# A change to a kernel

A Trainium2 kernel in Tile for eight cores. Each change is traced through the code before it is run; then its result is given, and at the end why.

## The inputs

From the reference program:

~~~python
D_MODEL = 2048
BATCH = 1
SEQ = 256
DEPTH = 2
MLA_HEADS = 8
MLA_Q_LORA = 512
MLA_KV_LORA = 512
MLA_NOPE = 128
MLA_ROPE = 64
MLA_V = 128
MLA_QK = MLA_NOPE + MLA_ROPE
MLSTM_HEADS = 4
MLSTM_DK = 128
MLSTM_DV = 256
MLSTM_CHUNK = 128
CONV_WIDTH = 4
FORGET_BIAS = 3.0
DIL_HEADS = 16
DIL_HEAD_DIM = 128
DIL_PATTERNS = ((128, 1), (512, 4), (2048, 16))
DIL_BLOCK = 128
Q_BLOCK = 128
D_FF = 4 * D_MODEL
ROPE_THETA = 10000.0
NORM_EPS = 1e-6
N_EVEN = (DEPTH + 1) // 2
N_ODD = DEPTH // 2
EVEN_SPLIT_SIZES = (MLA_Q_LORA, MLA_KV_LORA, MLA_ROPE, 2 * MLSTM_HEADS * MLSTM_DK,
                    MLSTM_HEADS * MLSTM_DV, MLSTM_HEADS, MLSTM_HEADS, MLSTM_HEADS * MLSTM_DV)
EVEN_IN = sum(EVEN_SPLIT_SIZES)
EVEN_MIX = MLA_HEADS * MLA_V + MLSTM_HEADS * MLSTM_DV
ODD_MIX = DIL_HEADS * DIL_HEAD_DIM
kernel_name = 'hybrid_mla_mlstm_dilated_trunk'
_drawn_inputs = setup_float32
def setup_float32(seed: int = 0) -> dict:
    key = jax.random.key(0)
    ks = jax.random.split(key, 18)
    f32 = jnp.float32
    res = (2 * DEPTH) ** -0.5
    def dense(k, shape, fan_in, gain=1.0):
        return jax.random.normal(k, shape, f32) * (gain * fan_in ** -0.5)
    def norm_gain(k, shape):
        return 1.0 + 0.05 * jax.random.normal(k, shape, f32)
    return {
        'x': jax.random.normal(ks[0], (BATCH, SEQ, D_MODEL), f32),
        'norm_mix': norm_gain(ks[1], (DEPTH, D_MODEL)),
        'norm_mlp': norm_gain(ks[2], (DEPTH, D_MODEL)),
        'ev_w_in': dense(ks[3], (N_EVEN, D_MODEL, EVEN_IN), D_MODEL),
        'mla_q_norm': norm_gain(ks[4], (N_EVEN, MLA_Q_LORA)),
        'mla_w_uq': dense(ks[5], (N_EVEN, MLA_Q_LORA, MLA_HEADS * MLA_QK), MLA_Q_LORA),
        'mla_kv_norm': norm_gain(ks[6], (N_EVEN, MLA_KV_LORA)),
        'mla_w_ukv': dense(ks[7], (N_EVEN, MLA_KV_LORA, MLA_HEADS * (MLA_NOPE + MLA_V)), MLA_KV_LORA),
        'mlstm_conv_w': dense(ks[8], (N_EVEN, CONV_WIDTH, 2 * MLSTM_HEADS * MLSTM_DK), CONV_WIDTH),
        'mlstm_conv_b': 0.01 * jax.random.normal(ks[9], (N_EVEN, 2 * MLSTM_HEADS * MLSTM_DK), f32),
        'mlstm_b_i': 0.1 * jax.random.normal(ks[10], (N_EVEN, MLSTM_HEADS), f32),
        'mlstm_b_f': FORGET_BIAS + 0.1 * jax.random.normal(ks[11], (N_EVEN, MLSTM_HEADS), f32),
        'ev_w_out': dense(ks[12], (N_EVEN, EVEN_MIX, D_MODEL), EVEN_MIX, res),
        'od_w_qkv': dense(ks[13], (N_ODD, D_MODEL, 3 * ODD_MIX), D_MODEL),
        'od_w_out': dense(ks[14], (N_ODD, ODD_MIX, D_MODEL), ODD_MIX, res),
        'mlp_w1': dense(ks[15], (DEPTH, D_MODEL, D_FF), D_MODEL),
        'mlp_w2': dense(ks[16], (DEPTH, D_FF, D_MODEL), D_FF, res),
        'norm_final': norm_gain(ks[17], (D_MODEL,)),
    }
def setup_float32(seed=0):
    import zlib
    import numpy as np
    out = dict(_drawn_inputs(seed))
    spreads = {}
    factors = {'norm_mix': 4.209,
     'mla_q_norm': 8.0,
     'mla_kv_norm': 8.0,
     'mlstm_conv_b': 200.0,
     'mlstm_b_i': 24.712,
     'mlstm_b_f': 64.0}
    for name, (base, spread) in spreads.items():
        noise = np.random.default_rng([zlib.crc32(name.encode()), seed]).standard_normal(out[name].shape)
        drawn = base * np.exp(spread * noise) if base else spread * noise
        out[name] = __import__('jax').numpy.asarray(drawn.astype(out[name].dtype))
    for name, factor in factors.items():
        out[name] = (out[name] * factor).astype(out[name].dtype)
    return out
def setup_inputs():
    return {k: jnp.asarray(v).astype(jnp.bfloat16) for k, v in setup_float32(0).items()}
~~~

## The kernel

This version passes the check below.

~~~python
import numpy as np
import concourse.bass as bass
from concourse import mybir
BF = mybir.dt.bfloat16
F32 = mybir.dt.float32
F32R = mybir.dt.float32r
AF = mybir.ActivationFunctionType
OP = mybir.AluOpType
AX = mybir.AxisListType
GROUPS = [list(range(8))]
EPS = 1e-6
NEG = -1e30
def input_shard_spec():
    ax = ("core_a", "core_b", "hbm")
    return {
        "mla_w_uq": (None, None, ax),
        "mla_w_ukv": (None, None, ax),
        "ev_w_out": (None, None, ax),
        "od_w_out": (None, None, ax),
        "mlp_w1": (None, None, ax),
        "mlp_w2": (None, ax, None),
    }
def _tables():
    pos = np.arange(256, dtype=np.float32)
    def cs(d):
        half = d // 2
        inv = 10000.0 ** (-np.arange(half, dtype=np.float32) * 2.0 / d)
        ang = pos[:, None] * inv[None, :].astype(np.float32)
        return np.cos(ang), np.sin(ang)
    c32, s32 = cs(64)
    c64, s64 = cs(128)
    cols = []
    for c, s in ((c32, s32), (c64, s64)):
        for h in range(2):
            r = slice(h * 128, h * 128 + 128)
            cols += [c[r], s[r]]
    i = np.arange(128)[:, None]
    j = np.arange(128)[None, :]
    d = i - j
    cnt_diag = (d >= 0) * 1.0 + ((d >= 0) & (d % 4 == 0)) + ((d >= 0) & (d % 16 == 0))
    d2 = d + 128
    cnt_off = (d2 <= 128) * 1.0 + (d2 % 4 == 0) + (d2 % 16 == 0)
    sc = float(np.sqrt(128.0))
    def lg(c):
        return np.where(c > 0, np.log(np.maximum(c, 1e-9)) * sc, NEG)
    cols += [lg(cnt_off), lg(cnt_diag)]
    return np.ascontiguousarray(np.concatenate(cols, axis=1).astype(np.float32))
class Weights:
    def __init__(self, srcs):
        self.srcs, self.chunks, self.ids, self.arrival, self.uses = srcs, [], [], None, 2
    def tile(self, k, o, n=128):
        return self.chunks[k // 8][:, (k % 8) * 256 + o:(k % 8) * 256 + o + n]
class Plan:
    def __init__(self, slots):
        self.now, self.cost, self.dma = 11.0, 0.0, 10.0
        self.slots, self.count, self.free = slots, 0, set()
        self.procs, self.events, self.loads, self.emit_load = [], {}, [], None
    def spawn(self, gen, prio):
        self.procs.append([gen, self.now, prio, None])
    def fire(self, name):
        self.events[name] = self.now + self.cost
    def release(self, ids):
        self.free.update(ids)
    def used(self, w):
        w.uses -= 1
        if w.uses == 0:
            self.release(w.ids)
    def pump(self):
        while self.loads:
            w = self.loads[0]
            n = len(w.srcs)
            if any(i >= 0 and i not in self.free for i in range(self.count - self.slots, self.count - self.slots + n)):
                return
            w.ids = list(range(self.count, self.count + n))
            self.count += n
            self.emit_load(w)
            self.dma = max(self.dma, self.now) + 1.6 * n
            w.arrival = self.dma + 2.0
            self.loads.pop(0)
    def _ready(self, p):
        need = p[3]
        if need is None:
            return p[1]
        if isinstance(need, Weights):
            return None if need.arrival is None else max(p[1], need.arrival)
        if all(e in self.events for e in need):
            return max([p[1]] + [self.events[e] for e in need])
        return None
    def run(self):
        self.pump()
        while self.procs:
            cand = [(r, p) for p in self.procs for r in [self._ready(p)] if r is not None]
            assert cand, "no process can run"
            if min(r for r, _ in cand) > self.now:
                self.now = min(r for r, _ in cand)
            p = min((q for q in cand if q[0] <= self.now), key=lambda q: (q[1][2], q[0]))[1]
            self.cost = 0.0
            try:
                lat, prio, need = next(p[0])
                self.now += self.cost
                p[1], p[3] = self.now + lat, need
                p[2] = p[2] if prio is None else prio
            except StopIteration:
                self.now += self.cost
                self.procs.remove(p)
            self.pump()
def kernel(tc, ins, outs):
    nc = tc.nc
    SYNC = mybir.DependencyInfo(mybir.DependencyClass.Sync, mybir.DependencyReason.DATA)
    pid = nc.sync.partition_id()
    hd = pid // 2
    out = outs[0]
    tab = nc.inline_tensor(_tables())
    from contextlib import ExitStack
    with ExitStack() as es:
        cst = es.enter_context(tc.sbuf_pool(name="cst", bufs=1))
        wp = es.enter_context(tc.sbuf_pool(name="wp", bufs=1))
        act = es.enter_context(tc.sbuf_pool(name="act", bufs=2))
        pp = es.enter_context(tc.psum_pool(name="pp", bufs=4))
        plan = Plan(24)
        recent = []
        def wdma(o, i, cost=1.5):
            ins_ = nc.sync.dma_start(out=o, in_=i)
            acc_ = 0.0
            for prev, c_ in reversed(recent):
                if acc_ >= 2.4:
                    tc.add_manual_dep(ins_.ins, prev.ins.name, SYNC, reason="pace weight loads")
                    break
                acc_ += c_
            recent.append((ins_, cost))
            return ins_
        def chunk():
            return wp.tile([128, 2048], BF, name="wch", tag="wch", bufs=plan.slots)
        x = ins["x"][0]
        win = ins["ev_w_in"][0]
        pa_ = nc.scalar.partition_id()
        pg_ = nc.gpsimd.partition_id()
        pv_ = nc.vector.partition_id()
        c256 = bass.ds(pid * 256, 256)
        c256a = bass.ds(pa_ * 256, 256)
        c256g = bass.ds(pg_ * 256, 256)
        def wcols(off, n):
            return win[:, bass.ds(off, n)].rearrange("(k p) n -> p k n", p=128)
        def k16(t):
            return t[:].rearrange("p (k n) -> p k n", k=16)
        def rows(ap):
            return ap.rearrange("o (k p) -> (o k) p", p=128)
        xn = [chunk() for h in range(2)]
        wA_ = [chunk() for _ in range(5)]
        wA = [k16(t) for t in wA_]
        G0 = cst.tile([24, 128], BF, name="G0")
        G = cst.tile([18, 128], BF, name="G")
        wkg = cst.tile([128, 16, 72], BF, name="wkg")
        T = cst.tile([128, 640], F32, name="T")
        wuq = cst.tile([128, 4, 192], BF, name="wuq")
        wukv = cst.tile([128, 4, 256], BF, name="wukv")
        xs = cst.tile([128, 2, 256], BF, name="xs")
        bif = cst.tile([128, 8], BF, name="bif")
        nc.scalar.dma_start(out=G0[0:16, :], in_=rows(ins["norm_mix"][0:1, :]))
        nc.scalar.dma_start(out=G0[16:20, :], in_=rows(ins["mla_q_norm"][0:1, :]))
        nc.scalar.dma_start(out=G0[20:24, :], in_=rows(ins["mla_kv_norm"][0:1, :]))
        wdma(xn[0][:], x[0:128, :])
        wact = cst.tile([128, 1], F32, name="wact")
        wz = cst.tile([128, 512], BF, name="wz")
        nc.vector.memset(wz[:], 0.0)
        nc.scalar.activation(wact[:], wz[:, 0:1], AF.Exp)
        wdma(wA[0], wcols(pid * 128, 128), 2.9)
        wdma(xn[1][:], x[128:256, :])
        wdma(wkg[:, :, 0:64], win[:, 1024:1088].rearrange("(k p) n -> p k n", p=128), 1.4)
        wdma(wkg[:, :, 64:72], win[:, 3136:3144].rearrange("(k p) n -> p k n", p=128), 0.9)
        nc.scalar.dma_start(out=G[8:12, :], in_=ins["mlstm_conv_w"][0, :, bass.ds(pa_ // 2 * 128, 128)])
        nc.scalar.dma_start(out=G[12:16, :], in_=ins["mlstm_conv_w"][0, :, bass.ds(pa_ // 2 * 128 + 512, 128)])
        nc.scalar.dma_start(out=G[16:17, :], in_=ins["mlstm_conv_b"][0:1, bass.ds(pa_ // 2 * 128, 128)])
        nc.scalar.dma_start(out=G[17:18, :], in_=ins["mlstm_conv_b"][0:1, bass.ds(pa_ // 2 * 128 + 512, 128)])
        wdma(wuq[:], ins["mla_w_uq"][0].rearrange("(k p) n -> p k n", p=128), 1.1)
        wdma(wukv[:], ins["mla_w_ukv"][0].rearrange("(k p) n -> p k n", p=128), 0.8)
        wdma(T[:, 0:128], tab[:, 0:128], 0.2)
        wdma(wA[1], wcols(hd * 128 + 1088, 128), 2.9)
        wdma(wA[2], wcols(hd * 128 + 1600, 128), 2.9)
        wdma(wA[4], wcols(pid * 128 + 2112, 128), 2.9)
        wdma(wA[3], wcols(pid * 128 + 3144, 128), 2.9)
        wdma(xs[:], x[:, c256].rearrange("(h t) n -> t h n", t=128), 0.4)
        wdma(T[:, 128:640], tab[:, 128:640], 0.8)
        hT = [k16(chunk()) for h in range(2)]
        plan.count = 9
        plan.dma = 35.0
        def emit_load(w):
            for src in w.srcs:
                t = chunk()
                for j in range(2):
                    wdma(t[:, j * 1024:(j + 1) * 1024].rearrange("p (k n) -> p k n", k=4),
                         src[j * 512:(j + 1) * 512, :].rearrange("(k p) n -> p k n", p=128), 0.8)
                w.chunks.append(t)
        plan.emit_load = emit_load
        def load_cols(src):
            w = Weights([src[i * 1024:(i + 1) * 1024, :] for i in range(src.shape[0] // 1024)])
            plan.loads.append(w)
            return w
        wo0 = load_cols(ins["ev_w_out"][0])
        w1 = [load_cols(ins["mlp_w1"][0][:, j * 256:(j + 1) * 256]) for j in range(4)]
        w2 = [load_cols(ins["mlp_w2"][0][:, j * 256:(j + 1) * 256]) for j in range(8)]
        wq = [load_cols(ins["od_w_qkv"][0][:, bass.ds(pid * 256 + t * 2048, 256)]) for t in range(3)]
        wo1 = load_cols(ins["od_w_out"][0])
        w1b = [load_cols(ins["mlp_w1"][1][:, j * 256:(j + 1) * 256]) for j in range(4)]
        w2b = [load_cols(ins["mlp_w2"][1][:, j * 256:(j + 1) * 256]) for j in range(8)]
        idf = cst.tile([128, 128], F32, name="idf")
        nc.gpsimd.memset(idf[:], 0.0)
        nc.gpsimd.affine_select(out=idf[:], in_=idf[:], compare_op=OP.not_equal, fill=1.0, base=0,
                                pattern=[[-1, 128]], channel_multiplier=1)
        nc.gpsimd.dma_start(out=G[0:2, :], in_=rows(ins["norm_mlp"][0:1, c256g]))
        nc.gpsimd.dma_start(out=G[2:4, :], in_=rows(ins["norm_mix"][1:2, c256g]))
        nc.gpsimd.dma_start(out=G[4:6, :], in_=rows(ins["norm_mlp"][1:2, c256g]))
        nc.gpsimd.dma_start(out=G[6:8, :], in_=ins["norm_final"][c256g].rearrange("(k p) -> k p", p=128))
        nc.gpsimd.dma_start(out=bif[:, 0:4], in_=ins["mlstm_b_i"][0:1, :].to_broadcast([128, 4]))
        nc.gpsimd.dma_start(out=bif[:, 4:8], in_=ins["mlstm_b_f"][0:1, :].to_broadcast([128, 4]))
        idb = cst.tile([128, 128], BF, name="idb")
        nc.vector.tensor_copy(idb[:], idf[:])
        mhalf = cst.tile([128, 2], F32, name="mhalf")
        nc.vector.memset(mhalf[:], -0.5)
        onesf = cst.tile([128, 1], F32, name="onesf")
        nc.vector.memset(onesf[:], 1.0)
        onesb = cst.tile([128, 1], BF, name="onesb")
        nc.vector.memset(onesb[:], 1.0)
        nones = cst.tile([128, 128], F32, name="nones")
        nc.gpsimd.memset(nones[:], -1.0)
        ntriu = cst.tile([128, 128], F32, name="ntriu")
        nc.gpsimd.affine_select(out=ntriu[:], in_=nones[:], compare_op=OP.is_ge, fill=0.0, base=0,
                                pattern=[[1, 128]], channel_multiplier=-1)
        masks = cst.tile([128, 384], BF, name="masks")
        nc.gpsimd.memset(masks[:, 0:128], 0.0)
        nc.gpsimd.affine_select(out=masks[:, 0:128], in_=masks[:, 0:128], compare_op=OP.is_ge, fill=NEG, base=0,
                                pattern=[[-1, 128]], channel_multiplier=1)
        mcaus, moff, mdiag = masks[:, 0:128], masks[:, 128:256], masks[:, 256:384]
        def mla_tab(h):
            return T[:, h * 64:h * 64 + 32], T[:, h * 64 + 32:h * 64 + 64]
        def dil_tab(h):
            return T[:, 128 + h * 128:192 + h * 128], T[:, 192 + h * 128:256 + h * 128]
        def mm(o, lhsT, rhs, start, stop):
            plan.cost += rhs.shape[-1] * 0.52e-3 + {BF: 0.0, F32R: 0.06}.get(rhs.dtype, rhs.shape[-1] * 0.52e-3 + 0.1)
            return nc.tensor.matmul(o, lhsT=lhsT, rhs=rhs, start=start, stop=stop)
        def transpose(o, i, ident):
            plan.cost += i.shape[0] * 0.6e-3
            return nc.tensor.transpose(o, i, ident)
        def acc(name):
            return pp.tile([128, 512], F32, name=name, tag="acc")
        def tps(name):
            return pp.tile([128, 512], F32, name=name, tag="tps")
        def tpsb(name):
            return pp.tile([128, 1024], BF, name=name, tag="tps")
        def col(name, n=1, dt=F32, bufs=4):
            return act.tile([128, n], dt, name=name, tag=name, bufs=bufs)
        wps = tps("warm")
        for i in range(7):
            mm(wps[:], lhsT=wz[:, 0:128], rhs=wz[:], start=True, stop=True)
        g = cst.tile([128, 42], F32, name="g")
        gps = tpsb("gps")
        nc.tensor.transpose(gps[:, 0:24], G0[:], idb[0:24, 0:24])
        nc.vector.tensor_copy(g[:, 0:24], gps[:, 0:24])
        gq = cst.tile([128, 1], F32, name="gq")
        def late_gains():
            gps = tpsb("gps")
            nc.tensor.transpose(gps[:, 0:18], G[:], idb[0:18, 0:18])
            nc.vector.tensor_copy(g[:, 24:42], gps[:, 0:18])
        biff = cst.tile([128, 2], F32, name="biff")
        def late_bias():
            nc.vector.tensor_copy(biff[:], bif[:].rearrange("p (a h) -> p a h", a=2)[:, :, bass.ds(pv_ // 2, 1)].rearrange("p a o -> p (a o)"))
        def rsqrt_mean(dst, ssq, n):
            nc.vector.tensor_scalar(out=dst, in0=ssq, scalar1=1.0 / n, scalar2=EPS, op0=OP.mult, op1=OP.add)
            nc.gpsimd.tensor_tensor(out=dst, in0=dst, in1=mhalf[:, 0:dst.shape[1]], op=OP.pow)
        def bcast_row(c, name):
            ps = tps("bcps")
            mm(ps[:, 0:128], lhsT=c.to_broadcast([128, 128]), rhs=idf[:], start=True, stop=True)
            r = act.tile([128, 128], F32, name=name, tag=name)
            nc.scalar.copy(r[:], ps[:, 0:128])
            return r
        def bc(ap, shape):
            return ap.unsqueeze(1).to_broadcast(shape)
        def exchange(h, dst, src, gather=True):
            if dst.dtype == BF:
                dst, src = dst.bitcast(F32), src.bitcast(F32)
            with tc.collective(replica_groups=GROUPS, shared_outs=[dst], sems=1, stream=f"h{h}") as cc:
                (s,) = cc.sems
                if gather:
                    cc.remote_dma_broadcast_einops(dst, src, remote_sem=s, repeat="R p f -> S p R f")
                else:
                    cc.remote_dma_broadcast_einops(dst, src, remote_sem=s, rearrange="R p S f -> S p R f")
                cc.wait_inc(s, 16, acquire=[dst])
        def ev_tile(h, n):
            return act.tile([128, 8, n], BF, name=f"ev{h}", tag=f"ev{h}", bufs=2)
        def mine_tile(h, n):
            return act.tile([128, n], BF, name=f"mine{h}", tag=f"mine{h}", bufs=2)
        def stat_into(mine, n, sqs):
            ps = tps("stps")
            for i, sq in enumerate(sqs):
                mm(ps[:, 0:1], lhsT=sq, rhs=onesb[:], start=i == 0, stop=i == len(sqs) - 1)
            nc.vector.tensor_copy(mine[:, n:n + 2].bitcast(F32), ps[:, 0:1])
        def stats_of(ev, n):
            return ev[:, :, n:n + 2].bitcast(F32).rearrange("p r o -> p (r o)")
        r2_, krr, rs0, rsb0, evc, kr_nat, lo_ = {}, {}, {}, {}, {}, {}, {}
        qkraw = cst.tile([128, 2, 3 + 256], F32R, name="qkraw")
        nc.vector.memset(qkraw[:, :, 0:3].bitcast(F32), 0.0)
        dcw = cst.tile([128, 8, 128], F32R, name="dcw")
        wuqr = cst.tile([128, 4, 192], F32R, name="wuqr")
        wukvr = cst.tile([128, 4, 256], F32R, name="wukvr")
        lfs = cst.tile([128, 2], F32, name="lfs")
        lft = cst.tile([128, 2, 2], F32, name="lft")
        gts = cst.tile([128, 2, 2], F32, name="gts")
        kTm = cst.tile([128, 256], BF, name="kTm")
        vm = cst.tile([128, 2, 128], BF, name="vm")
        og, qTm, rhsA = {}, {}, {}
        qkT_, qkrT_ = {}, {}
        va = cst.tile([128, 2, 128], BF, name="va")
        kTd = cst.tile([128, 2, 256], BF, name="kTd")
        vd = cst.tile([128, 2, 256], BF, name="vd")
        minem, xres = {}, {}
        xps, trs = {}, {}
        def idle_pe(n):
            for i in range(n):
                mm(wps[:], lhsT=wz[:, 0:128], rhs=wz[:], start=True, stop=True)
        def do_tr(h, i):
            ps = tpsb("xtp")
            for k in range(8):
                transpose(ps[:, k * 128:(k + 1) * 128], xn[h][:, (8 * i + k) * 128:(8 * i + k + 1) * 128], idb[:])
            xps[h, i] = ps
        def do_hi(h, i):
            tr = act.tile([128, 8, 128], F32, name="tr", tag="tr")
            s_ = slice(8 * i, 8 * i + 8)
            nc.vector.tensor_tensor(out=tr[:], in0=xps[h, i][:].rearrange("p (k t) -> p k t", k=8),
                                    in1=g[:, s_].unsqueeze(2).to_broadcast([128, 8, 128]), op=OP.mult)
            nc.scalar.copy(hT[h][:, s_, :], tr[:])
            trs[h, i] = tr
        def do_lo(h, i, eng):
            if i == 0:
                lo_[h] = act.tile([128, 16, 128], BF, name="lo", tag=f"mp{h}", bufs=1)
            s_ = slice(8 * i, 8 * i + 8)
            eng.tensor_tensor(out=lo_[h][:, s_, :], in0=trs[h, i][:], in1=hT[h][:, s_, :], op=OP.subtract)
        cps = {}
        def do_c(h, i):
            if i == 0:
                cps[h] = acc("ps1")
            src = (hT[h], lo_[h])[i]
            for k in range(16):
                mm(cps[h][:, 0:128], lhsT=wA[0][:, k], rhs=src[:, k], start=i == 0 and k == 0, stop=i == 1 and k == 15)
        def do_cpost(h):
            ps1 = cps[h]
            mine = act.tile([128, 130], F32R, name=f"minec{h}", tag=f"minec{h}", bufs=1)
            sq = act.tile([128, 128], F32, name="sqc", tag="dg")
            nc.scalar.activation(sq[:], ps1[:, 0:128], AF.Square)
            nc.vector.tensor_scalar(out=mine[:, 0:128], in0=ps1[:, 0:128], scalar1=gq[:], scalar2=None, op0=OP.mult)
            sps = tps("stps")
            mm(sps[:, 0:1], lhsT=sq[:], rhs=onesf[:], start=True, stop=True)
            nc.vector.tensor_copy(mine[:, 128:130], sps[:, 0:1].to_broadcast([128, 2]))
            ev = act.tile([128, 8, 130], F32R, name=f"evc{h}", tag=f"ev{h}", bufs=2)
            exchange(h, ev[:], mine[:])
            evc[h] = ev
            plan.fire(f"c{h}")
        xssq = {}
        def do_sq(h):
            xssq[h] = col("ssq")
            sqx = act.tile([128, 2048], BF, name="sqj", tag=f"ev{h}", bufs=2)
            nc.scalar.activation(sqx[:], xn[h][:], AF.Square, accum_out=xssq[h][:])
        def do_rs(h):
            rs = col("rs0")
            rsqrt_mean(rs[:], xssq[h][:], 2048.0)
            rs0[h] = rs
            r2 = col("r2")
            nc.vector.tensor_scalar(out=r2[:], in0=rs[:], scalar1=rs[:], scalar2=1.0 / 512.0, op0=OP.mult, op1=OP.mult)
            r2_[h] = r2
        def do_kg(h):
            ps2 = tps("gkr")
            for i, src in enumerate((hT[h], lo_[h])):
                for k in range(16):
                    mm(ps2[:, 0:72], lhsT=src[:, k], rhs=wkg[:, k], start=i == 0 and k == 0, stop=i == 1 and k == 15)
            nc.vector.scalar_tensor_tensor(
                out=gts[:, :, h:h + 1],
                in0=ps2[:, 64:72].rearrange("p (a n) -> p a n", a=2)[:, :, bass.ds(pv_ // 2, 1)],
                scalar=rs0[h][:], in1=biff[:].unsqueeze(2), op0=OP.mult, op1=OP.add)
            kr = act.tile([128, 64], F32, name="kr", tag="kr")
            nc.vector.tensor_scalar(out=kr[:], in0=ps2[:, 0:64], scalar1=rs0[h][:], scalar2=None, op0=OP.mult)
            kr2 = kr[:].rearrange("p (a n) -> p a n", a=2)
            cos, sin = mla_tab(h)
            ka = act.tile([128, 2, 32], F32, name="ka", tag="ra")
            kb = act.tile([128, 2, 32], F32, name="kb", tag="rb")
            ko = act.tile([128, 64], F32, name="ko", tag="ko")
            nc.gpsimd.tensor_tensor(out=ka[:], in0=kr2, in1=bc(cos, [128, 2, 32]), op=OP.mult)
            nc.gpsimd.tensor_tensor(out=kb[:], in0=kr2, in1=bc(sin, [128, 2, 32]), op=OP.mult)
            nc.gpsimd.tensor_tensor(out=ko[:, 0:32], in0=ka[:, 0], in1=kb[:, 1], op=OP.subtract)
            nc.gpsimd.tensor_tensor(out=ko[:, 32:64], in0=ka[:, 1], in1=kb[:, 0], op=OP.add)
            krr[h] = ko
            plan.fire(f"kr{h}")
        def do_gates():
            f = gts[:, 1, :]
            nc.vector.scalar_tensor_tensor(out=lft[:, 0], in0=f, scalar=-1.0, in1=f, op0=OP.mult, op1=OP.min)
            nc.scalar.activation(lft[:, 0], lft[:, 0], AF.Exp)
            nc.scalar.activation(lft[:, 1], lft[:, 0], AF.Ln, bias=1.0)
            nc.scalar.activation(wact[:], wz[:, 0:1], AF.Exp)
            nc.vector.scalar_tensor_tensor(out=lfs[:], in0=f, scalar=0.0, in1=lft[:, 1], op0=OP.min, op1=OP.subtract)
        def do_conv(h, psqk):
            rsb = rsb0[h]
            c0 = 3 + h * 128
            nc.vector.tensor_tensor(out=qkraw[:, :, c0:c0 + 128], in0=psqk[:, 0:256].rearrange("p (a t) -> p a t", a=2),
                                    in1=bc(rsb[:], [128, 2, 128]), op=OP.mult)
            return c0
        def do_conv2(h, c0):
            psc = tps("conv")
            for a in range(2):
                for j in range(4):
                    mm(psc[:, a * 128:(a + 1) * 128], lhsT=dcw[:, 4 * a + j], rhs=qkraw[:, a, c0 - 3 + j:c0 - 3 + j + 128],
                       start=j == 0, stop=j == 3)
            cv = act.tile([128, 2, 128], F32, name="cv", tag="cv")
            for a in range(2):
                nc.vector.tensor_scalar(out=cv[:, a], in0=psc[:, a * 128:(a + 1) * 128], scalar1=g[:, 40 + a:41 + a], scalar2=None, op0=OP.add)
            tq = act.tile([128, 2, 128], F32, name="tq", tag="tq")
            nc.scalar.activation(tq[:], cv[:], AF.Tanh, scale=0.5)
            q_ = act.tile([128, 128], BF, name="qTm", tag="qTm")
            nc.vector.scalar_tensor_tensor(out=q_[:], in0=tq[:, 0], scalar=1.0, in1=cv[:, 0], op0=OP.add, op1=OP.mult)
            nc.vector.scalar_tensor_tensor(out=kTm[:, h * 128:(h + 1) * 128], in0=tq[:, 1], scalar=1.0, in1=cv[:, 1], op0=OP.add, op1=OP.mult)
            qTm[h] = q_
        def do_v(h):
            ps = tps("psv")
            for k in range(16):
                mm(ps[:, 0:128], lhsT=hT[h][:, k], rhs=wA[4][:, k], start=k == 0, stop=k == 15)
            nc.scalar.mul(vm[:, h], ps[:, 0:128], rs0[h][:])
        def do_o(h):
            ps = tps("pso")
            for k in range(16):
                mm(ps[:, 0:128], lhsT=wA[3][:, k], rhs=hT[h][:, k], start=k == 0, stop=k == 15)
            o_ = act.tile([128, 128], F32, name="og", tag="og", bufs=1)
            nc.vector.tensor_tensor(out=o_[:], in0=ps[:, 0:128], in1=rsb0[h][:], op=OP.mult)
            th = act.tile([128, 128], F32, name="oth", tag="oth")
            nc.scalar.activation(th[:], o_[:], AF.Tanh, scale=0.5)
            og[h] = th
        def until(t):
            return max(0.0, t - plan.now - plan.cost), None, None
        def g_start():
            do_tr(0, 0)
            do_tr(0, 1)
            idle_pe(4)
            do_hi(0, 0)
            do_hi(0, 1)
            do_lo(0, 0, nc.gpsimd)
            do_lo(0, 1, nc.vector)
            do_sq(0)
            do_c(0, 0)
            idle_pe(1)
            do_tr(1, 0)
            do_tr(1, 1)
            do_c(0, 1)
            nc.vector.tensor_copy(gq[:], g[:, bass.ds(pv_ + 16, 1)])
            do_hi(1, 0)
            do_cpost(0)
            do_lo(1, 0, nc.gpsimd)
            do_hi(1, 1)
            do_sq(1)
            do_rs(0)
            late_gains()
            late_bias()
            do_kg(0)
            do_lo(1, 1, nc.vector)
            rsb0[0] = bcast_row(rs0[0][:], "rsb0")
            idle_pe(4)
            do_c(1, 0)
            do_c(1, 1)
            do_cpost(1)
            tc.keep_in_program_order(nc.gpsimd.tensor_copy(wuqr[:], wuq[:]))
            tc.keep_in_program_order(nc.gpsimd.tensor_copy(wukvr[:], wukv[:]))
            do_rs(1)
            do_kg(1)
            rsb0[1] = bcast_row(rs0[1][:], "rsb0")
            do_gates()
            plan.now = 26.0
            plan.fire("gates")
            for j in range(8):
                tc.keep_in_program_order(nc.gpsimd.tensor_scalar(out=dcw[:, j], in0=idf[:], scalar1=g[:, 32 + j:33 + j], scalar2=None, op0=OP.mult))
            plan.release([0, 1, 2])
            psqk = [acc("psqk") for h in range(2)]
            c0s = []
            for j, t in ((0, 26.0), (1, 30.5)):
                for h in range(2):
                    yield until(t)
                    for k in range(16):
                        mm(psqk[h][:, j * 128:(j + 1) * 128], lhsT=wA[1 + j][:, k], rhs=hT[h][:, k], start=k == 0, stop=k == 15)
                    if j == 1:
                        c0s.append(do_conv(h, psqk[h]))
            for h in range(2):
                yield until(32.8)
                do_conv2(h, c0s[h])
                plan.fire(f"qk{h}")
            for h in range(2):
                yield until(33.5)
                do_v(h)
                plan.fire(f"v{h}")
            for h in range(2):
                yield until(36.5)
                do_o(h)
                plan.fire(f"o{h}")
            plan.release(range(3, 9))
            yield until(38.0)
            for h in range(2):
                ps = tpsb("xrt")
                for j in range(2):
                    transpose(ps[:, j * 128:(j + 1) * 128], xs[:, h, j * 128:(j + 1) * 128], idb[:])
                xt = act.tile([128, 2, 128], F32, name=f"xres{h}", tag=f"xres{h}", bufs=2)
                nc.scalar.copy(xt[:], ps[:, 0:256].rearrange("p (a t) -> p a t", a=2))
                xres[h] = xt
            nc.vector.tensor_copy(masks[:, 128:384], T[:, 384:640])
        def pv_transposes(P, h):
            pt = tpsb("ptps")
            for b in range(h + 1):
                transpose(pt[:, b * 128:(b + 1) * 128], P[:, b * 128:(b + 1) * 128], idb[:])
            PT = act.tile([128, 2, 128], BF, name="PT", tag="PT", bufs=6)
            nc.vector.tensor_copy(PT[:, 0:h + 1], pt[:, 0:128 * (h + 1)].rearrange("p (b t) -> p b t", b=h + 1))
            return PT
        def g_mlstm(h):
            yield 0.5, None, ("gates",)
            lf = lfs[:, h:h + 1]
            yield 3.5, None, None
            nk = 128 * (h + 1)
            ps = tps("aps")
            def rowmat(b):
                o = ps[:, b * 128:(b + 1) * 128]
                mm(o, lhsT=gts[:, 0, b:b + 1].to_broadcast([128, 128]), rhs=idf[:], start=True, stop=False)
                mm(o, lhsT=lfs[:, b:b + 1].to_broadcast([128, 128]), rhs=ntriu[:], start=False, stop=b != h)
                if b == 1:
                    mm(o, lhsT=lfs[:, 0:1].to_broadcast([128, 128]), rhs=nones[:], start=False, stop=False)
                if b == h:
                    mm(o, lhsT=idb[:], rhs=mcaus, start=False, stop=True)
            for b in range(h + 1):
                rowmat(b)
            psb = tps("bps")
            mm(psb[:, 0:1], lhsT=ntriu[:], rhs=lf, start=True, stop=h == 0)
            if h == 1:
                mm(psb[:, 0:1], lhsT=nones[:], rhs=lfs[:, 0:1], start=False, stop=True)
            mx = col("mx")
            nc.vector.tensor_reduce(out=mx[:], in_=ps[:, 0:nk], axis=AX.X, op=OP.max)
            nmx = col("nmx")
            nc.vector.tensor_scalar(out=nmx[:], in0=mx[:], scalar1=0.0, scalar2=-1.0, op0=OP.max, op1=OP.mult)
            p = act.tile([128, 256], F32, name="pm", tag="pm")
            nc.scalar.activation(p[:, 0:nk], ps[:, 0:nk], AF.Exp, bias=nmx[:])
            fl = col("fl")
            nc.vector.tensor_scalar(out=fl[:], in0=psb[:, 0:1], scalar1=nmx[:], scalar2=85.0, op0=OP.add, op1=OP.min)
            nc.scalar.activation(fl[:], fl[:], AF.Exp)
            yield 3.0, None, (f"qk{h}",)
            yield 3.2, None, None
            pss = tps("sps")
            mm(pss[:, 0:nk], lhsT=qTm[h][:], rhs=kTm[:, 0:nk], start=True, stop=True)
            W = act.tile([128, 256], F32, name="Wm", tag="Wm")
            den = col("den")
            nc.vector.scalar_tensor_tensor(out=W[:, 0:nk], in0=pss[:, 0:nk], scalar=0.25 * 128.0 ** -0.5, in1=p[:, 0:nk],
                                           op0=OP.mult, op1=OP.mult, accum_out=den[:])
            nc.vector.scalar_tensor_tensor(out=den[:], in0=den[:], scalar=-1.0, in1=den[:], op0=OP.mult, op1=OP.max)
            nc.vector.tensor_tensor(out=den[:], in0=den[:], in1=fl[:], op=OP.max)
            nc.vector.reciprocal(den[:], den[:])
            Wb = act.tile([128, 256], BF, name="Wb", tag="Wb")
            nc.vector.tensor_scalar(out=Wb[:, 0:nk], in0=W[:, 0:nk], scalar1=den[:], scalar2=0.5, op0=OP.mult, op1=OP.mult)
            yield 1.8, None, (f"v{h}",)
            WT = pv_transposes(Wb, h)
            yield 0.6, None, (f"o{h}",)
            yield 1.0, None, None
            pso = tps("hps")
            for b in range(h + 1):
                mm(pso[:, 0:128], lhsT=vm[:, b], rhs=WT[:, b], start=b == 0, stop=b == h)
            nc.vector.scalar_tensor_tensor(out=minem[h][:, 128:256], in0=og[h][:], scalar=1.0, in1=pso[:, 0:128], op0=OP.add, op1=OP.mult)
            plan.fire(f"mlstm{h}")
        def softmax(psS, nk, scale):
            mx = col("smx")
            nc.vector.tensor_reduce(out=mx[:], in_=psS[:, 0:nk], axis=AX.X, op=OP.max)
            nc.vector.tensor_scalar(out=mx[:], in0=mx[:], scalar1=-scale, scalar2=None, op0=OP.mult)
            p = act.tile([128, 256], BF, name="pa", tag="pa", bufs=4)
            den = col("sden")
            nc.scalar.activation(p[:, 0:nk], psS[:, 0:nk], AF.Exp, bias=mx[:], scale=scale, accum_out=den[:])
            nc.vector.reciprocal(den[:], den[:])
            nc.vector.tensor_scalar(out=p[:, 0:nk], in0=p[:, 0:nk], scalar1=den[:], scalar2=None, op0=OP.mult)
            return p
        def g_mla(h):
            yield 0.0, None, (f"c{h}", f"kr{h}")
            yield (24.5 if h == 0 else 30.0) - plan.now, None, None
            ev = evc[h]
            ssq = col("ssqc", 2)
            nc.vector.tensor_reduce(out=ssq[:], in_=ev[:, :, 128:129].bitcast(F32).rearrange("p (a r) o -> p a (r o)", a=2), axis=AX.X, op=OP.add)
            rs = rs0[h]
            rr = col("rr", 2)
            nc.vector.tensor_scalar(out=rr[:], in0=ssq[:], scalar1=r2_[h][:], scalar2=EPS, op0=OP.mult, op1=OP.add)
            nc.gpsimd.tensor_tensor(out=rr[:], in0=rr[:], in1=mhalf[:, 0:2], op=OP.pow)
            nc.vector.tensor_scalar(out=rr[:], in0=rr[:], scalar1=rs[:], scalar2=None, op0=OP.mult)
            ps = acc("psq")
            for k in range(4):
                mm(ps[:, 0:192], lhsT=ev[:, k, 0:128], rhs=wuqr[:, k], start=k == 0, stop=k == 3)
            for k in range(4):
                mm(ps[:, 192:448], lhsT=ev[:, 4 + k, 0:128], rhs=wukvr[:, k], start=k == 0, stop=k == 3)
            qk = act.tile([128, 2, 128], F32, name="qkn", tag="qkn")
            qr = ps[:, 128:192].rearrange("p (a n) -> p a n", a=2)
            cos, sin = mla_tab(h)
            ra = act.tile([128, 2, 32], F32, name="ra", tag="ra")
            rb = act.tile([128, 2, 32], F32, name="rb", tag="rb")
            ro = act.tile([128, 64], F32, name="ro", tag="ro")
            nc.scalar.mul(qk[:, 0], ps[:, 0:128], rr[:, 0:1])
            nc.vector.scalar_tensor_tensor(out=ra[:], in0=qr, scalar=rr[:, 0:1], in1=bc(cos, [128, 2, 32]), op0=OP.mult, op1=OP.mult)
            nc.vector.scalar_tensor_tensor(out=rb[:], in0=qr, scalar=rr[:, 0:1], in1=bc(sin, [128, 2, 32]), op0=OP.mult, op1=OP.mult)
            nc.scalar.mul(qk[:, 1], ps[:, 192:320], rr[:, 1:2])
            nc.vector.tensor_tensor(out=ro[:, 0:32], in0=ra[:, 0], in1=rb[:, 1], op=OP.subtract)
            nc.vector.tensor_tensor(out=ro[:, 32:64], in0=ra[:, 1], in1=rb[:, 0], op=OP.add)
            nc.scalar.mul(va[:, h], ps[:, 320:448], rr[:, 1:2])
            yield 1.5, None, None
            tp = tps("mtp")
            transpose(tp[:, 0:128], qk[:, 0], idf[:])
            transpose(tp[:, 128:256], qk[:, 1], idf[:])
            transpose(tp[0:64, 256:384], krr[h][:], idf[:])
            transpose(tp[0:64, 384:512], ro[:], idf[:])
            qkT = cst.tile([128, 2, 128], F32R, name=f"qkT{h}")
            qkrT = cst.tile([64, 2, 128], F32R, name=f"qkrT{h}")
            nc.scalar.copy(qkT[:], tp[:, 0:256].rearrange("p (a t) -> p a t", a=2))
            nc.vector.tensor_copy(qkrT[:], tp[0:64, 256:512].rearrange("p (a t) -> p a t", a=2))
            qkT_[h], qkrT_[h] = qkT, qkrT
            yield 0.9, None, (() if h == 0 else ("kTa",))
            nk = 128 * (h + 1)
            S = tps("Sa")
            for b in range(h + 1):
                o = S[:, b * 128:(b + 1) * 128]
                mm(o, lhsT=qkT[:, 0], rhs=qkT_[b][:, 1], start=True, stop=False)
                mm(o, lhsT=qkrT[:, 1], rhs=qkrT_[b][:, 0], start=False, stop=b != h)
                if b == h:
                    mm(o, lhsT=idb[:], rhs=mcaus, start=False, stop=True)
            if h == 0:
                plan.fire("kTa")
            p = softmax(S, nk, 192.0 ** -0.5)
            yield 2.0, None, None
            PT = pv_transposes(p, h)
            yield 0.6, None, None
            pso = tps("oa")
            for b in range(h + 1):
                mm(pso[:, 0:128], lhsT=va[:, b], rhs=PT[:, b], start=b == 0, stop=b == h)
            nc.scalar.copy(minem[h][:, 0:128], pso[:, 0:128])
            plan.fire(f"mla{h}")
        EX = 4.2
        def send_x(h, xt, gi):
            mine = mine_tile(h, 258)
            for j in range(2):
                nc.vector.tensor_scalar(out=mine[:, j * 128:(j + 1) * 128], in0=xt[:, j], scalar1=g[:, gi + j:gi + j + 1],
                                        scalar2=None, op0=OP.mult)
            sq = act.tile([128, 2, 128], BF, name="sqx", tag="sqx")
            nc.scalar.activation(sq[:], xt[:], AF.Square)
            return mine, sq
        def send_x2(h, mine, sq):
            stat_into(mine, 256, [sq[:, 0], sq[:, 1]])
            ev = ev_tile(h, 258)
            exchange(h, ev[:], mine[:])
            plan.dma = max(plan.dma, plan.now) + 1.5
            return ev
        def g_out(h, ev, ws, kmap, gi):
            yield EX, h, ws
            ps = acc("pso")
            for m in range(2):
                for i in range(16):
                    k, src = kmap(i, ev)
                    mm(ps[:, m * 128:(m + 1) * 128], lhsT=ws.tile(k, m * 128), rhs=src, start=i == 0, stop=i == 15)
            plan.used(ws)
            xt = act.tile([128, 2, 128], F32, name=f"xres{h}", tag=f"xres{h}", bufs=2)
            nc.vector.tensor_tensor(out=xt[:], in0=ps[:, 0:256].rearrange("p (a t) -> p a t", a=2), in1=xres[h][:], op=OP.add)
            xres[h] = xt
            mine, sq = send_x(h, xt, gi)
            yield 1.0, None, None
            return send_x2(h, mine, sq)
        def g_mlp(h, ev, wa, wb):
            yield EX, 10 + h, wa[0]
            ssq = col("ssqx")
            nc.vector.tensor_reduce(out=ssq[:], in_=stats_of(ev, 256), axis=AX.X, op=OP.add)
            rs = col("rs2")
            nc.vector.tensor_scalar(out=rs[:], in0=ssq[:], scalar1=1.0 / 2048.0, scalar2=EPS, op0=OP.mult, op1=OP.add)
            nc.vector.reciprocal(rs[:], rs[:])
            ht = act.tile([128, 8, 128], BF, name=f"hid{h}", tag=f"hid{h}", bufs=1)
            for b in range(2):
                ps = acc("hps")
                for m in range(4):
                    mc = b * 4 + m
                    yield 0.0, None, wa[mc // 2]
                    for k in range(16):
                        mm(ps[:, m * 128:(m + 1) * 128], lhsT=wa[mc // 2].tile(k, mc % 2 * 128),
                           rhs=ev[:, k // 2, (k % 2) * 128:(k % 2) * 128 + 128], start=k == 0, stop=k == 15)
                    if m % 2 == 1:
                        plan.used(wa[mc // 2])
                r = act.tile([128, 512], F32, name="relu", tag="relu", bufs=3)
                nc.scalar.activation(r[:], ps[:], AF.Relu)
                nc.vector.tensor_tensor(out=ht[:, b * 4:b * 4 + 4], in0=r[:].rearrange("p (m t) -> p m t", m=4),
                                        in1=r[:].rearrange("p (m t) -> p m t", m=4), op=OP.mult)
            rs2b = bcast_row(rs[:], "rs2b")
            yield 1.3, None, None
            mp = act.tile([128, 8, 256], BF, name=f"mp{h}", tag=f"mp{h}", bufs=1)
            for b in range(4):
                ps = acc("pps")
                for m in range(4):
                    mc = b * 4 + m
                    if m % 2 == 0:
                        yield 0.0, None, wb[mc // 2]
                    for k in range(8):
                        mm(ps[:, m * 128:(m + 1) * 128], lhsT=wb[mc // 2].tile(k, mc % 2 * 128), rhs=ht[:, k], start=k == 0, stop=k == 7)
                    if m % 2 == 1:
                        plan.used(wb[mc // 2])
                dst = mp[:, 2 * b:2 * b + 2, :].rearrange("p a n -> p (a n)")
                if b % 2 == 0:
                    nc.scalar.copy(dst, ps[:])
                else:
                    nc.vector.tensor_copy(dst, ps[:])
            ev = ev_tile(h, 256)
            exchange(h, ev[:], mp[:], gather=False)
            plan.dma = max(plan.dma, plan.now) + 1.5
            yield EX + 0.6, h, None
            ps = tps("sum")
            for r in range(8):
                mm(ps[:, 0:256], lhsT=idb[:], rhs=ev[:, r], start=r == 0, stop=r == 7)
            xt = act.tile([128, 2, 128], F32, name=f"xres{h}", tag=f"xres{h}", bufs=2)
            nc.vector.tensor_tensor(out=xt[:], in0=ps[:, 0:256].rearrange("p (a t) -> p a t", a=2),
                                    in1=bc(rs2b[:], [128, 2, 128]), op=OP.mult)
            nc.vector.tensor_tensor(out=xt[:], in0=xt[:], in1=xres[h][:], op=OP.add)
            xres[h] = xt
            return xt
        def g_dil(h, ev):
            yield EX, h, wq[0]
            ssq = col("ssqx")
            nc.vector.tensor_reduce(out=ssq[:], in_=stats_of(ev, 256), axis=AX.X, op=OP.add)
            rs = col("rsd")
            rsqrt_mean(rs[:], ssq[:], 2048.0)
            ps = acc("qkps")
            psv = acc("vps")
            for j, dst in enumerate((ps[:, 0:256], ps[:, 256:512], psv[:, 0:256])):
                if j:
                    yield 0.0, None, wq[j]
                for k in range(16):
                    mm(dst, lhsT=ev[:, k // 2, (k % 2) * 128:(k % 2) * 128 + 128], rhs=wq[j].tile(k, 0, 256), start=k == 0, stop=k == 15)
                plan.used(wq[j])
                if j == 1:
                    cos, sin = dil_tab(h)
                    da = act.tile([128, 4, 2, 64], F32, name="da", tag="relu", bufs=3)
                    db = act.tile([128, 4, 2, 64], F32, name="db", tag="relu", bufs=3)
                    qkr = act.tile([128, 4, 128], BF, name="qkr", tag="qkn")
                    nc.vector.scalar_tensor_tensor(out=da[:].rearrange("p a b n -> p (a b) n"), in0=ps[:].rearrange("p (a n) -> p a n", n=64),
                                                   scalar=rs[:], in1=bc(cos, [128, 8, 64]), op0=OP.mult, op1=OP.mult)
                    nc.vector.scalar_tensor_tensor(out=db[:].rearrange("p a b n -> p (a b) n"), in0=ps[:].rearrange("p (a n) -> p a n", n=64),
                                                   scalar=rs[:], in1=bc(sin, [128, 8, 64]), op0=OP.mult, op1=OP.mult)
                    nc.vector.tensor_tensor(out=qkr[:, :, 0:64], in0=da[:, :, 0], in1=db[:, :, 1], op=OP.subtract)
                    nc.vector.tensor_tensor(out=qkr[:, :, 64:128], in0=da[:, :, 1], in1=db[:, :, 0], op=OP.add)
                if j == 2:
                    nc.scalar.mul(vd[:, h], psv[:, 0:256], rs[:])
            yield 0.3, None, None
            tp = tpsb("dtp")
            for a in range(4):
                transpose(tp[:, a * 128:(a + 1) * 128], qkr[:, a], idb[:])
            qT = act.tile([128, 2, 128], BF, name="qTd", tag="qTa")
            nc.scalar.copy(qT[:], tp[:, 0:256].rearrange("p (a t) -> p a t", a=2))
            nc.vector.tensor_copy(kTd[:, :, h * 128:(h + 1) * 128], tp[:, 256:512].rearrange("p (a t) -> p a t", a=2))
            nk = 128 * (h + 1)
            mine = mine_tile(h, 256)
            yield 0.9, None, (() if h == 0 else ("kTd",))
            P = []
            for a in range(2):
                S = tps("Sd")
                mm(S[:, 0:nk], lhsT=qT[:, a], rhs=kTd[:, a, 0:nk], start=True, stop=False)
                mm(S[:, 0:nk], lhsT=idb[:], rhs=masks[:, 256:384] if h == 0 else masks[:, 128:384], start=False, stop=True)
                P.append(softmax(S, nk, 128.0 ** -0.5))
            if h == 0:
                plan.fire("kTd")
            PT = []
            for a in range(2):
                yield 1.9 if a == 0 else 0.5, None, None
                PT.append(pv_transposes(P[a], h))
            for a in range(2):
                yield 0.5 if a == 0 else 0.3, None, None
                pso = tps("od")
                for b in range(h + 1):
                    mm(pso[:, 0:128], lhsT=vd[:, b, a * 128:(a + 1) * 128], rhs=PT[a][:, b], start=b == 0, stop=b == h)
                nc.scalar.copy(mine[:, a * 128:(a + 1) * 128], pso[:, 0:128])
            ev = ev_tile(h, 256)
            exchange(h, ev[:], mine[:])
            plan.dma = max(plan.dma, plan.now) + 1.5
            return ev
        def g_final(h, xt):
            xg = act.tile([128, 2, 128], BF, name="xg", tag="qTa")
            for j in range(2):
                nc.vector.tensor_scalar(out=xg[:, j], in0=xt[:, j], scalar1=g[:, 30 + j:31 + j], scalar2=None, op0=OP.mult)
            sq = act.tile([128, 2, 128], BF, name="sqx", tag="sqx")
            nc.scalar.activation(sq[:], xt[:], AF.Square)
            yield 1.0, None, None
            tp = tpsb("ftp")
            for j in range(2):
                transpose(tp[:, j * 128:(j + 1) * 128], xg[:, j], idb[:])
            mine = mine_tile(h, 258)
            nc.vector.tensor_copy(mine[:, 0:256], tp[:, 0:256])
            ev = send_x2(h, mine, sq)
            yield EX, None, None
            ssq = col("ssqx")
            nc.vector.tensor_reduce(out=ssq[:], in_=stats_of(ev, 256), axis=AX.X, op=OP.add)
            rs = col("rsf")
            rsqrt_mean(rs[:], ssq[:], 2048.0)
            o = act.tile([128, 8, 256], BF, name="o", tag=f"mp{h}", bufs=1)
            nc.vector.tensor_scalar(out=o[:], in0=ev[:, :, 0:256], scalar1=rs[:], scalar2=None, op0=OP.mult)
            nc.sync.dma_start(out=out[0, h * 128:(h + 1) * 128, :], in_=o[:].rearrange("p r n -> p (r n)"))
        def kmap0(i, ev):
            return (i, ev[:, i, 0:128]) if i < 8 else (i, ev[:, i - 8, 128:256])
        def kmap1(i, ev):
            return i, ev[:, i // 2, (i % 2) * 128:(i % 2) * 128 + 128]
        def g_half(h):
            minem[h] = mine_tile(h, 256)
            yield 0.0, h, (f"mla{h}", f"mlstm{h}")
            ev = ev_tile(h, 256)
            exchange(h, ev[:], minem[h][:])
            plan.dma = max(plan.dma, plan.now) + 1.5
            ev = yield from g_out(h, ev, wo0, kmap0, 24)
            xt = yield from g_mlp(h, ev, w1, w2)
            mine, sq = send_x(h, xt, 26)
            yield 1.0, h, None
            ev = send_x2(h, mine, sq)
            ev = yield from g_dil(h, ev)
            ev = yield from g_out(h, ev, wo1, kmap1, 28)
            xt = yield from g_mlp(h, ev, w1b, w2b)
            yield from g_final(h, xt)
        with tc.manual_schedule(engines={mybir.EngineType.PE, mybir.EngineType.Activation, mybir.EngineType.DVE}):
            for h in range(2):
                plan.spawn(g_half(h), h)
            plan.spawn(g_start(), 5)
            for h in range(2):
                plan.spawn(g_mla(h), 2 + h)
                plan.spawn(g_mlstm(h), 2 + h)
            plan.run()
~~~

## The check

Each version is built for the chip and then run in the instruction-level simulator with its race detector on. The run must end, and the outputs must be finite and agree with the reference within bounds. A version can fail by a data race, a semaphore race, a deadlock, NaN or inf, wrong values, a read of memory that it has not written, or a refusal by the build. The simulator fills memory that was never written with NaN and refuses most reads of bytes that still belong to an earlier tile. Tile gives a tile its slot at its first write; tiles of one tag take their slots in the order in which the code first writes them, while other ready work may be reordered; a deadlock over slots is found when the kernel is built. The race detector takes semaphore waits and drains, with what follows from them, as order. Queue order serves between TensorE's matmuls and transposes, except in the row-tile case below; on another engine it does not order a compute instruction's write after an earlier compute instruction's read, whatever the distance. It also counts as data races, when nothing orders them, two engines on one PSUM bank and 32-partition quadrant, reads included; two matmuls from different row tiles of one tiling mode into one bank and quadrant; and two Pool instructions in which different Q7 cores both read or both write the same 16 partitions, the cores being counted from each operand's start partition. A wait on an engine's compute instruction covers its earlier compute instructions. Most reads of SBUF or PSUM bytes last written under another tensor's name are refused, padding included.

## Change 1, to the kernel above

~~~diff
--- before.py
+++ after.py
@@ -347,6 +347,9 @@
             sq = act.tile([128, 128], F32, name="sqc", tag="dg")
             nc.scalar.activation(sq[:], ps1[:, 0:128], AF.Square)
             nc.vector.tensor_scalar(out=mine[:, 0:128], in0=ps1[:, 0:128], scalar1=gq[:], scalar2=None, op0=OP.mult)
+            return mine, sq
+        def do_cpost2(h, ms):
+            mine, sq = ms
             sps = tps("stps")
             mm(sps[:, 0:1], lhsT=sq[:], rhs=onesf[:], start=True, stop=True)
             nc.vector.tensor_copy(mine[:, 128:130], sps[:, 0:1].to_broadcast([128, 2]))
@@ -447,31 +450,34 @@
             do_tr(1, 1)
             do_c(0, 1)
             nc.vector.tensor_copy(gq[:], g[:, bass.ds(pv_ + 16, 1)])
+            sqc = do_cpost(0)
             do_hi(1, 0)
-            do_cpost(0)
+            do_cpost2(0, sqc)
             do_lo(1, 0, nc.gpsimd)
             do_hi(1, 1)
-            do_sq(1)
             do_rs(0)
             late_gains()
             late_bias()
             do_kg(0)
+            rsb0[0] = bcast_row(rs0[0][:], "rsb0")
             do_lo(1, 1, nc.vector)
-            rsb0[0] = bcast_row(rs0[0][:], "rsb0")
-            idle_pe(4)
+            do_sq(1)
+            plan.now, plan.cost = 23.5, 0.0
+            yield until(24.2)
             do_c(1, 0)
             do_c(1, 1)
-            do_cpost(1)
-            tc.keep_in_program_order(nc.gpsimd.tensor_copy(wuqr[:], wuq[:]))
-            tc.keep_in_program_order(nc.gpsimd.tensor_copy(wukvr[:], wukv[:]))
+            do_cpost2(1, do_cpost(1))
+            nc.scalar.copy(wuqr[:], wuq[:])
+            nc.scalar.copy(wukvr[:], wukv[:])
+            plan.fire("wup")
+            yield until(27.5)
             do_rs(1)
             do_kg(1)
             rsb0[1] = bcast_row(rs0[1][:], "rsb0")
             do_gates()
-            plan.now = 26.0
             plan.fire("gates")
             for j in range(8):
-                tc.keep_in_program_order(nc.gpsimd.tensor_scalar(out=dcw[:, j], in0=idf[:], scalar1=g[:, 32 + j:33 + j], scalar2=None, op0=OP.mult))
+                nc.vector.tensor_scalar(out=dcw[:, j], in0=idf[:], scalar1=g[:, 32 + j:33 + j], scalar2=None, op0=OP.mult)
             plan.release([0, 1, 2])
             psqk = [acc("psqk") for h in range(2)]
             c0s = []
@@ -573,8 +579,8 @@
             nc.vector.tensor_scalar(out=p[:, 0:nk], in0=p[:, 0:nk], scalar1=den[:], scalar2=None, op0=OP.mult)
             return p
         def g_mla(h):
-            yield 0.0, None, (f"c{h}", f"kr{h}")
-            yield (24.5 if h == 0 else 30.0) - plan.now, None, None
+            yield 0.0, None, (f"c{h}", f"kr{h}", "wup")
+            yield max(0.0, (26.5 if h == 0 else 31.0) - plan.now), None, None
             ev = evc[h]
             ssq = col("ssqc", 2)
             nc.vector.tensor_reduce(out=ssq[:], in_=ev[:, :, 128:129].bitcast(F32).rearrange("p (a r) o -> p a (r o)", a=2), axis=AX.X, op=OP.add)
~~~

### Trace

1. Hunks in order.
 - `do_cpost` is cut in two. The first half keeps Square, the gq scaling and the tiles `mine` (tag minec{h}, bufs 1) and `sq` (tag dg, bufs 2). `do_cpost2` holds the tps tile `stps`, the statistic copy, the exchange and `fire(c{h})`.
 - `g_start`: `do_cpost(0)` moves before `do_hi(1, 0)`. `do_sq(1)` and the first `bcast_row` move, and `idle_pe(4)` goes. Two yields, at 24.2 and 27.5, are inserted.
 - The wuqr and wukvr casts go from Pool to ScalarE, a new event "wup" appears, and `plan.now` becomes 23.5 earlier instead of 26.0.
 - The eight `dcw` builds go from Pool to VectorE.
 - `g_mla` also needs "wup" and starts no earlier than 26.5 or 31.0, clamped at 0.

2. The `do_cpost` split. `sq` and `mine[:, 0:128]` are written in the first half, and `gq` is copied on the line above `sqc = do_cpost(0)`, so it is written before it is read. `do_cpost2` unpacks `mine, sq = ms`; the matmul reads sq, then columns 128:130 of mine are written, then the exchange sends all 130 columns. No byte of mine goes unwritten. Nothing between the halves allocates tag dg or minec0. The nested call `do_cpost2(1, do_cpost(1))` restores the old sequence for h=1.

3. Does the stretched section overfill tag tps, which has four slots? First writes run warm, gps, xtp00, xtp01, xtp10, xtp11, stps0, gps, gkr0, bcps. warm is last touched by `idle_pe(1)`, which precedes `do_tr(1, 0)`, and the first gps is copied out at the start. So xtp10 and xtp11 take those two slots, or those of xtp00/xtp01, which `do_hi(0, 0)` and `do_hi(0, 1)` have read. At stps0 at most xtp10 and xtp11 are live, since xtp00 and xtp01 are finished. After `do_hi(1, 1)` every tile is read at once. Removing `idle_pe(4)` only drops a later use of a tile already written; warm is released earlier.

4. Moved reads for h=1. `do_sq(1)` reads xn[1], whose plan id is released only later by `plan.release([0, 1, 2])`. It writes sqj in tag ev1 before evc[1] takes its slot of the same tag, the old order. `do_rs(1)` needs `xssq[1]`, set before the 24.2 yield. `do_c(1, 1)` needs both halves of lo_[1]; `do_lo(1, 0, nc.gpsimd)` and `do_lo(1, 1, nc.vector)` both precede it. Tag tr has two slots: its fourth tile needs the first two read by `do_lo(0, ..)`, emitted far above.

5. The planner by hand. At 11.0 both `g_half`, `g_mla` and `g_mlstm` run to their first waits, then `g_start` goes. It sets now=23.5, cost=0, and `until(24.2)` gives 0.7. "wup" and "gates" are not fired, so only `g_start` is a candidate, and it resumes at 24.2. `do_c(1, ..)` costs 32 × 128 × 0.52e-3, about 2.1, so wup fires near 26.4 and `until(27.5)` leaves about 1.1. `g_mla(0)` has c0, kr0 and wup; it waits to 26.5 and is emitted before `g_start` resumes. `g_mla(1)` waits for kr1, fired in `do_kg(1)`, then until 31.0. While `g_start` runs, "no process can run" is not reached, since `g_start` always yields a need of None.

6. Does `g_mla(0)`, emitted ahead of `do_rs(1)`, read anything not yet written? evc[0], rs0[0], r2_[0] and krr[0] come from the first segment, and wuqr/wukvr from the two `nc.scalar.copy` lines before `plan.fire("wup")`. Its later S uses qkT_[0], qkrT_[0] and `mcaus`, built by Pool at the start. h=1 waits for "kTa" before reading qkT_[0]. All are emitted earlier, so Tile can track each dependency.

7. New interleaving in shared tags. Tags ra and rb have two slots, now in the order ka(0), ra of mla 0, ka(1), ra of mla 1. ka(1) waits for Pool's reads of ka(0), which depend only on the earlier `do_kg(0)`. mla 1's ra waits for mla 0's `ro` lines, in the same block as their writes. Could VectorE and Pool wait on each other? VectorE waits on Pool for mla 0's pow; that pow needs only a VectorE line just above it. Pool's ka(1) needs kr from a VectorE line after that. Every wait points back in emission order, so there is no cycle.

8. Tag acc, four banks: ps1(0), ps1(1), psq(0), psqk0, psqk1, psq(1). ps1(0) is read by `do_cpost(0)` before psqk1 needs a fifth allocation. Only the psqk pair lives across yields, while each psq is drained inside its block. tps tiles never span a yield in these generators. No slot is held by a later instruction on an in-order queue.

9. Engine legality. ScalarE writes F32R from bf16 in SBUF; it already writes F32R in `nc.scalar.copy(qkT[:], ...)`. VectorE writes `dcw` in F32R from idf with the fp32 [128, 1] scalar `g[:, 32 + j:33 + j]`, filled by `late_gains()` above; `qkraw` is already a VectorE F32R output. Both operands start at partition 0, so there is no quadrant mismatch of the kind the Trainium skill's "VectorE: DVE Perf Modes" describes. `do_conv2` reads dcw after these lines.

10. Waits of the removed `keep_in_program_order` lines: they tied Pool ordering only for the moved casts and builds, which now sit on queues kept in program order by `manual_schedule`. Data dependencies through wuqr, wukvr and dcw remain tracked. PSUM pairs in `do_cpost`, with ScalarE and VectorE both reading cps, are one tile on one bank, which Tile serializes.

11. Weight loads. With count 24, the next load needs id 0, so pumping at the two new yields emits nothing. After `plan.release([0, 1, 2])` all readers of xn and wA[0] have been emitted: `do_sq(1)` and `do_c(1, 1)` are the last. hT[1] has its slot before that. The two exchange streams keep one order, c0 and c1 before the half exchanges, on every core.

12. Weighing. No uninitialised read, slot cycle or illegal operand follows from the printed lines, and the arithmetic is unchanged. The riskiest new access is `g_mla(0)` reading wuqr/wukvr while `g_start` is suspended; the added "wup" need, fired after both ScalarE copies, closes it. The forecast is a pass.

Verdict before the run: it passes the check (chance of passing: 88 in 100).

### Result

The version passed the check.

## Why change 1 passed

A near version read memory that it had not written, or went out of bounds:

~~~text
concourse.bass_interp.WorkerFailure: Worker process crashed during simulation: 1 (exit code 1), 2 (exit code 1), 3 (exit code 1), 4 (exit code 1), 5 (exit code 1), 7 (exit code 1), 8 (exit code 1)
Worker 1 raised RuntimeError: Attempt to read data for sbuf tensor wuqr_202 (id: 38) accessed memory that's uninitialized
(The other workers' errors are in this exception's `raised`, and on stderr.)
~~~

From that version to this one:

~~~diff
--- before.py
+++ after.py
@@ -463,5 +463,5 @@
             do_lo(1, 1, nc.vector)
             do_sq(1)
-            plan.now = 23.0
+            plan.now, plan.cost = 23.5, 0.0
             yield until(24.2)
             do_c(1, 0)
@@ -470,4 +470,5 @@
             nc.scalar.copy(wuqr[:], wuq[:])
             nc.scalar.copy(wukvr[:], wukv[:])
+            plan.fire("wup")
             yield until(27.5)
             do_rs(1)
@@ -579,5 +580,5 @@
             return p
         def g_mla(h):
-            yield 0.0, None, (f"c{h}", f"kr{h}")
+            yield 0.0, None, (f"c{h}", f"kr{h}", "wup")
             yield max(0.0, (26.5 if h == 0 else 31.0) - plan.now), None, None
             ev = evc[h]
~~~

The likeliest break was the order of emission. `g_mla(0)` has priority 2 and `g_start` priority 5, so whenever both are ready `g_mla(0)` is emitted first, and its `rhs=wuqr[:, k]` would then precede `nc.scalar.copy(wuqr[:], wuq[:])`. Tile derives its waits from the order in which the code writes and reads; a read emitted before the only write has no writer to wait for.

In the near version `plan.now = 23.0` kept the cost of the first segment: transposes 2.46, `idle_pe` 1.33, `do_c(0, ..)` 2.13, `do_kg(0)` 1.20, the rest 0.33, about 7.45 in all. `until(24.2)` gave 0 and `now` became about 30.45, past 26.5, with c0 and kr0 fired long before. `g_mla(0)` went first, and the message is "sbuf tensor wuqr_202 (id: 38) accessed memory that's uninitialized".

Here `plan.cost` is 0, so `g_start` resumes at 24.2, and the `"wup"` need, fired after both copies, holds `g_mla(0)` whatever the clock says. By the code either edit would restore the order; each alone is not run. The rule comes from the planner's code and the message.

On a chip. No chip run of this version is shown, and a pass in the simulator leaves that open.

The trace in hindsight. Steps 5 and 6 decided it: they ran the planner clock, and named "wup" as what puts both copies ahead of the reads. Recounted, `do_c(1, ..)` costs 2.13 and the statistic 0.10, so wup fires near 26.43 and 1.07 remains to 27.5, as step 5 has it.

Step 8 is false in "Only the psqk pair lives across yields": `hps` and `pps` in `g_mlp`, and `qkps` in `g_dil`, also span yields. These stood before and the change does not touch them.

The pass settles the doubts over tags tps, ra and rb, and acc, for the build and simulator only.

To carry over. When a planner fixes emission order by estimated times and a producer moves behind a new yield, check that an event fired after the producer gates every consumer, and whether cost accumulated so far is still added to a reset clock.
